# A change to a kernel

A Trainium2 kernel in Tile for eight cores. Each change is traced through the code before it is run; then its result is given, and at the end why.

## The inputs

From the reference program:

~~~python
D_MODEL = 1024
BATCH = 1
SEQ = 1024
DEPTH = 1
GRID_W = 64
MEM_LEN = 256
BRANCH_W = D_MODEL // 2
N_BRANCH = 3
DN_HEADS = 4
DN_HEAD_DIM = BRANCH_W // DN_HEADS
DN_CHUNK = 64
CONV_W = 5
CONV_PAD = CONV_W // 2
ATT_HEADS = 8
ATT_KV_HEADS = 2
ATT_GROUP = ATT_HEADS // ATT_KV_HEADS
ATT_HEAD_DIM = BRANCH_W // ATT_HEADS
ROPE_AXIS_DIM = ATT_HEAD_DIM // 2
ROPE_PAIRS = ROPE_AXIS_DIM // 2
ROPE_THETA = 10000.0
Q_BLOCK = 128
X_HEADS = 4
X_HEAD_DIM = BRANCH_W // X_HEADS
D_FF = 4 * D_MODEL
EPS = 1e-6
DN_QKV_COLS = 3 * BRANCH_W
DN_Z_COLS = BRANCH_W
DN_BETA_COLS = 2 * DN_HEADS
DN_ALPHA_COLS = 2 * DN_HEADS
ATT_Q_COLS = ATT_HEADS * ATT_HEAD_DIM
ATT_KV_COLS = ATT_KV_HEADS * ATT_HEAD_DIM
X_Q_COLS = X_HEADS * X_HEAD_DIM
GATE_COLS = N_BRANCH * D_MODEL
IN_SPLITS = (DN_QKV_COLS, DN_Z_COLS, DN_BETA_COLS, DN_ALPHA_COLS, ATT_Q_COLS, ATT_KV_COLS, ATT_KV_COLS, X_Q_COLS, GATE_COLS)
IN_COLS = sum(IN_SPLITS)
~~~

## The kernel

This version passes the check below. Parts that the changes do not touch are left out, as marked.

~~~python
import numpy as np
import ml_dtypes
import concourse.bass as bass
from concourse import mybir
F32 = mybir.dt.float32
BF = mybir.dt.bfloat16
ACT = mybir.ActivationFunctionType
ALU = mybir.AluOpType
AX = mybir.AxisListType
GROUPS = [list(range(8))]
EPS = 1e-6
def input_shard_spec():
    return {}
def _tables():
    bf = ml_dtypes.bfloat16
    p = np.arange(128)
    eye = np.eye(128, dtype=np.float32)
    rev = eye[::-1].copy()
    le = (p[:, None] <= p[None, :]).astype(np.float32)
    gt = (p[:, None] > p[None, :]).astype(np.float32)
    ones = np.ones((128, 128), np.float32)
    neg = np.where(p[None, :] < p[:, None], -30000.0, 0.0).astype(np.float32)
# ... lines 23 to 28 left out
    cb = np.concatenate([eye, rev, ones, np.tile(neg, (1, 4))] + masks, axis=1).astype(bf)
# ... lines 30 to 37 left out
        ss = np.stack([s, -s], 2).reshape(1024, 64)
# ... lines 39 to 45 left out
def blk(j):
    return slice(j * 128, (j + 1) * 128)
def flat(ap):
    return ap.rearrange("p a b -> p (a b)")
def tri(ap, a):
    return ap.rearrange("p (a b) -> p a b", a=a)
def kernel(tc, ins, outs):
    nc = tc.nc
    out = outs[0]
    x, mem, w_in = ins["x"], ins["mem"], ins["w_in"]
    cb_d, cf_d, rope_d, perm_d, xsel_d, flag_d = [nc.inline_tensor(t, name=n) for t, n in zip(_tables(), ["tcb", "tcf", "trope", "tperm", "txsel", "tflag"])]
    pid = nc.partition_id()
    dr = pid % 2
    hd = pid // 2
    left, right = "left", "right"
    def pool(name, side, **kw):
        with tc.using_default_side(side):
            cm = tc.sbuf_pool(name=name, **kw)
            return cm, cm.__enter__()
    cst_cm, cst = pool("cst", left, bufs=1)
    wst_cm, wst = pool("wst", left, bufs=7)
    p1b_cm, p1b = pool("p1b", right, bufs=1)
    p1a_cm, p1a = pool("p1a", left, bufs=1)
    ps_cm = tc.psum_pool(name="ps", bufs=1)
    ps = ps_cm.__enter__()
    def PB(nm):
        return ps.tile([128, 1024], F32, tag="big", bufs=2, name=nm)
    def PM(nm, dt=F32):
        return ps.tile([128, 512 if dt == F32 else 1024], dt, tag="mm", bufs=3, name=nm)
    def PF(nm, dt=F32):
        return ps.tile([128, 512 if dt == F32 else 1024], dt, tag="fl", bufs=1, name=nm)
    mm = nc.tensor.matmul
    tp = nc.tensor.transpose
    tt = nc.vector.tensor_tensor
    stt = nc.vector.scalar_tensor_tensor
    ts = nc.vector.tensor_scalar
    act = nc.scalar.activation
    gtt = nc.gpsimd.tensor_tensor
    def row8(ap):
        return ap.unsqueeze(1).to_broadcast([128, 8, 128])
    def col(ap, n=8, m=128):
        return ap.unsqueeze(2).to_broadcast([128, n, m])
    perm = cst.tile([128, 128], BF, name="perm")
    nc.sync.dma_start(out=perm[:], in_=perm_d[bass.ds(dr, 1), :, :].rearrange("o p f -> p (o f)"))
    cb = cst.tile([128, 1792], BF, name="cb")
    ident, revI, ones_b = cb[:, 0:128], cb[:, 128:256], cb[:, 256:384]
    neg4 = cb[:, 384:896]
    def lmask(l):
        return cb[:, 896 + 128 * l:1024 + 128 * l]
    rows = p1a.tile([39, 128], BF, name="rows")
    for i, nm in enumerate(("mix_norm_w", "mem_norm_w", "ffn_norm_w")):
        nc.scalar.dma_start(out=rows[8 * i:8 * i + 8, :], in_=ins[nm][0, :].rearrange("(k p) -> k p", p=128))
    for i in range(3):
        nc.gpsimd.dma_start(out=rows[24 + 5 * i:29 + 5 * i, :], in_=ins["dn_conv_w"][0, :, bass.ds(hd * 128 + 512 * i, 128)])
    scal = cst.tile([128, 4], F32, name="scal")
    nc.gpsimd.dma_start(out=scal[:, 1:2], in_=ins["dn_a_log"][0, bass.ds(dr, 1), bass.ds(hd, 1)].to_broadcast([128, 1]))
    nc.gpsimd.dma_start(out=scal[:, 2:3], in_=ins["dn_dt_bias"][0, bass.ds(dr, 1), bass.ds(hd, 1)].to_broadcast([128, 1]))
    nc.gpsimd.dma_start(out=scal[:, 0:1], in_=flag_d[bass.ds(dr, 1), :].to_broadcast([128, 1]))
    qkw = cst.tile([128, 2, 64], F32, name="qkw")
    nc.gpsimd.dma_start(out=qkw[:, 0], in_=ins["q_norm_w"][0:1, :].to_broadcast([128, 64]))
    nc.gpsimd.dma_start(out=qkw[:, 1], in_=ins["k_norm_w"][0:1, :].to_broadcast([128, 64]))
    xts = []
    xbig = [wst.tile([128, 4, 1024], BF, tag="w", name="xt") for _ in range(2)]
    for j in range(8):
        t = xbig[j // 4][:, j % 4]
        nc.sync.dma_start(out=t, in_=x[0, bass.ds((j + dr * (7 - 2 * j)) * 128, 128), :])
        xts.append(t)
        if j == 1:
            nc.sync.dma_start(out=cb[:, 0:384], in_=cb_d[:, 0:384])
    def wcols(c0, n):
        return w_in[0, :, bass.ds(c0, n)].rearrange("(k p) c -> p k c", p=128)
    wqkv = p1a.tile([128, 3, 8, 128], BF, name="wqkv")
    nc.sync.dma_start(out=wqkv[:, 1], in_=wcols(hd * 128 + 512, 128))
    watt = p1a.tile([128, 8, 194], BF, name="watt")
    nc.sync.dma_start(out=watt[:, :, 0:64], in_=wcols(pid * 64 + 2064, 64))
    nc.sync.dma_start(out=watt[:, :, 64:128], in_=wcols((pid // 4) * 64 + 2576, 64))
    nc.sync.dma_start(out=watt[:, :, 128:192], in_=wcols((pid // 4) * 64 + 2704, 64))
    nc.sync.dma_start(out=watt[:, :, 192:193], in_=wcols(dr * 4 + hd + 2048, 1), allow_slow_non_contiguous=True)
    nc.sync.dma_start(out=watt[:, :, 193:194], in_=wcols(dr * 4 + hd + 2056, 1), allow_slow_non_contiguous=True)
    cf = cst.tile([128, 512], F32, name="cf")
    nc.sync.dma_start(out=cf[:], in_=cf_d[:, :])
    U_le, U_gt, ones_f, ident_f = [cf[:, blk(i)] for i in range(4)]
    nc.sync.dma_start(out=wqkv[:, 0], in_=wcols(hd * 128, 128))
    rope = p1a.tile([128, 2, 8, 64], F32, name="rope")
    nc.sync.dma_start(out=rope[:].rearrange("p a b c -> p (a b c)"), in_=rope_d[bass.ds(dr, 1), :, :].rearrange("o p f -> p (o f)"))
    nc.sync.dma_start(out=wqkv[:, 2], in_=wcols(hd * 128 + 1024, 128))
    nc.sync.dma_start(out=cb[:, 384:1792], in_=cb_d[:, 384:1792])
    wxq = p1a.tile([128, 8, 128], BF, name="wxq")
    nc.sync.dma_start(out=wxq[:], in_=wcols(hd * 128 + 2832, 128))
    xown = cst.tile([128, 1024], BF, name="xown")
    nc.sync.dma_start(out=xown[:], in_=x[0, bass.ds(pid * 128, 128), :])
    mts = []
    for j in range(2):
        t = p1b.tile([128, 1024], BF, tag="memt", bufs=2, name="memt")
        nc.sync.dma_start(out=t[:], in_=mem[0, j * 128:(j + 1) * 128, :])
        mts.append(t)
    wkv = p1b.tile([128, 8, 256], BF, name="wkv")
    for a in range(2):
        nc.sync.dma_start(out=wkv[:, :, blk(a)], in_=ins["w_mem_kv"][0, :, bass.ds(hd * 128 + 512 * a, 128)].rearrange("(k p) c -> p k c", p=128))
    xsel = cst.tile([128, 256], BF, name="xsel")
    nc.sync.dma_start(out=xsel[:], in_=xsel_d[bass.ds(pid // 4, 1), :, :].rearrange("o p f -> p (o f)"))
    dnw = cst.tile([128, 128], BF, name="dnw")
    nc.sync.dma_start(out=dnw[:], in_=ins["dn_norm_w"][0:1, :].to_broadcast([128, 128]))
    fnw = cst.tile([128, 1024], BF, name="fnw")
    nc.sync.dma_start(out=fnw[:], in_=ins["final_norm_w"][:].unsqueeze(0).to_broadcast([128, 1024]))
    gch = []
    for c in range(7):
        t = wst.tile([128, 8, 512], BF, tag="w", name="wg")
# ... lines 154 to 157 left out
    for n in (1, 2, 0):
        t = wst.tile([128, 4, 1024], BF, tag="w", name="wb")
# ... lines 160 to 168 left out
    for c in range(2):
        t = wst.tile([128, 4, 1024], BF, tag="w", name="wo")
# ... lines 171 to 173 left out
    def load_up(pl, bufs):
        c = len(wup)
        t = pl.tile([128, 8, 512], BF, tag="w", bufs=bufs, name="wup")
        return wup.append(t), t, ins["w_up"][0, :, c * 512:(c + 1) * 512].rearrange("(k p) c -> p k c", p=128)
    def load_dn(pl, bufs):
        c = len(wdn)
        t = pl.tile([128, 4, 1024], BF, tag="w", bufs=bufs, name="wdn")
        return wdn.append(t), t, ins["w_down"][0, c * 512:(c + 1) * 512, :].rearrange("(k p) c -> p k c", p=128)
    def load(f, pl, bufs, after=None):
        _, t, src = f(pl, bufs)
        if after is not None:
            nc.scalar.copy(t[0:1, 0, 0:1], after)
        nc.sync.dma_start(out=t[:], in_=src)
    for _ in range(2):
        load(load_up, wst, 7)
    Ya = cst.tile([128, 8, 192], BF, name="Ya")
    Yo = cst.tile([128, 8, 128], BF, name="Yo")
    Ra = cst.tile([128, 8, 192], BF, name="Ra")
    Ro = cst.tile([128, 8, 128], BF, name="Ro")
    gT = cst.tile([128, 3, 8, 128], BF, name="gT")
    zs = cst.tile([128, 4, 128], BF, name="zs")
    xoT = cst.tile([128, 8, 128], BF, name="xoT")
    wvec = cst.tile([128, 39], F32, name="wvec")
    wmix, wmem, wffn = wvec[:, 0:8], wvec[:, 8:16], wvec[:, 16:24]
    nhalf = cst.tile([128, 16], F32, name="nhalf")
    nc.gpsimd.memset(nhalf[:], -0.5)
    epsc = cst.tile([128, 1], F32, name="epsc")
    nc.gpsimd.memset(epsc[:], EPS)
    pc = p1a.tile([128, 3, 1028], BF, name="pc")
    nc.gpsimd.memset(pc[:, :, 0:2], 0.0)
    nc.gpsimd.memset(pc[:, :, 1026:1028], 0.0)
    def rsq(o, i, n, scale):
        nc.gpsimd.tensor_scalar(o, i, scale, EPS, ALU.mult, ALU.add)
        gtt(o, o, nhalf[:, 0:n], ALU.pow)
    sm = cst.tile([128, 12, 8], F32, name="sm")
    sp, g, nal, bet, bk2, kbs, vbs = [sm[:, i] for i in range(7)]
    act(nal[:, 0:1], scal[:, 1:2], ACT.Exp)
    ss = cst.tile([128, 16], F32, name="ss")
    rs = cst.tile([128, 16], F32, name="rs")
    def sumsq(t, c, on_act):
        jk = p1a.tile([128, 1024], BF, tag="junk", bufs=2, name="junk")
        if on_act:
            act(jk[:], t, ACT.Square, accum_out=ss[:, c:c + 1])
        else:
            nc.vector.tensor_tensor_reduce(jk[:], t, t, 1.0, 0.0, ALU.mult, ALU.add, ss[:, c:c + 1])
    xT = p1a.tile([128, 8, 1024], BF, name="xT")
    for h in range(2):
        for j in range(4 * h, 4 * h + 4):
            sumsq(xts[j], j, j not in (1, 4))
        for d2 in range(4):
            pt = PM("ptx", BF)
            for dd in range(2):
                d = d2 * 2 + dd
                for j in range(4):
                    tp(pt[:, dd * 512 + j * 128:dd * 512 + j * 128 + 128], xts[4 * h + j][:, blk(d)], perm[:])
            if h == 0 and d2 == 0:
                pw = PF("prow", BF)
                tp(pw[:, 0:39], rows[:], ident[0:39, 0:39])
                nc.vector.tensor_copy(wvec[:], pw[:, 0:39])
            for dd in range(2):
                d = d2 * 2 + dd
                o = xT[:, d, h * 512:(h + 1) * 512]
                i = pt[:, dd * 512:dd * 512 + 512]
                if dd and not (h and d2 == 3):
                    act(o, i, ACT.Copy, scale=wmix[:, d:d + 1])
                else:
                    ts(o, i, wmix[:, d:d + 1], None, ALU.mult)
        rsq(rs[:, 4 * h:4 * h + 4], ss[:, 4 * h:4 * h + 4], 4, 1.0 / 1024)
    permf = p1a.tile([128, 128], F32, name="permf")
    nc.vector.tensor_copy(permf[:], perm[:])
    diag = p1a.tile([128, 3, 5, 128], BF, name="diag")
    weff = cst.tile([128, 3, 5], F32, name="weff")
    wdf = cst.tile([128, 3, 5], F32, name="wdf")
    cw3 = tri(wvec[:, 24:39], 3)
    tt(wdf[:], cw3[:, :, ::-1], cw3, ALU.subtract)
    stt(flat(weff[:]), flat(wdf[:]), scal[:, 0:1], wvec[:, 24:39], ALU.mult, ALU.add)
    dgr = p1a.tile([128, 8, 128], F32, tag="f4", bufs=5, name="dgr")
    for h in range(2):
        sl = slice(4 * h, 4 * h + 4)
        tt(dgr[:, sl], perm[:].unsqueeze(1).to_broadcast([128, 4, 128]), col(rs[:, sl], 4), ALU.mult)
    for i in (1, 0, 2):
        for t in range(5):
            ts(diag[:, i, t], ident, weff[:, i, t:t + 1], None, ALU.mult)
    R = p1a.tile([128, 1024], F32, name="R")
    cvT = p1b.tile([128, 3, 1024], BF, name="cvT")
    qT, kT, vT = cvT[:, 0], cvT[:, 1], cvT[:, 2]
    def qkv_mm(i, h):
        pp = PM("ppq")
        for k in range(8):
            mm(pp[:], wqkv[:, i, k], xT[:, k, h * 512:(h + 1) * 512], start=k == 0, stop=k == 7)
        return pp
    def qkv_ev(i, h, pp):
        tt(pc[:, i, 2 + h * 512:2 + (h + 1) * 512], pp[:], R[:, h * 512:(h + 1) * 512], ALU.mult)
    def conv(i, h):
        pp = PM("ppc")
        for t in range(5):
            mm(pp[:], diag[:, i, t], pc[:, i, t + h * 512:t + h * 512 + 512], start=t == 0, stop=t == 4)
        act(cvT[:, i, h * 512:(h + 1) * 512], pp[:], ACT.Silu)
    kp = [qkv_mm(1, 0), qkv_mm(1, 1)]
    pp = PF("prl")
    mm(pp[:, 0:8], permf[:], rs[:, 0:8], start=True, stop=True)
    rsl = cst.tile([128, 8], F32, name="rsl")
    nc.vector.tensor_copy(rsl[:], pp[:, 0:8])
    for h in range(2):
        pp = PB("prr")
        mm(pp[:, 0:512], ones_f, flat(dgr[:, 4 * h:4 * h + 4]), start=True, stop=True)
        nc.scalar.copy(R[:, h * 512:(h + 1) * 512], pp[:, 0:512])
        qkv_ev(1, h, kp[h])
    pa = p1a.tile([128, 8, 194], F32, name="pa")
    for j2 in range(4):
        pp = PM("ppa")
# ... lines 285 to 288 left out
        for jj in range(2):
            j = j2 * 2 + jj
            act(pa[:, j, :], pp[:, jj * 256:jj * 256 + 194], ACT.Copy, scale=rsl[:, j:j + 1])
    act(sp, pa[:, :, 193], ACT.Softplus, bias=scal[:, 2:3])
    ts(g, sp, nal[:, 0:1], -1.0, ALU.mult, ALU.mult)
    gU = p1a.tile([128, 8, 128], F32, tag="f4", bufs=5, name="gU")
    tt(gU[:], row8(U_le), col(g), ALU.mult)
    qp = [qkv_mm(0, 0), qkv_mm(0, 1)]
    pg = PF("pg")
    mm(pg[:, 0:8], U_le, g, start=True, stop=True)
    mm(pg[:, 8:16], U_gt, g, start=True, stop=True)
    mm(pg[:, 16:24], ones_f, g, start=True, stop=True)
    eg = cst.tile([128, 24], F32, name="eg")
    act(eg[:], pg[:, 0:24], ACT.Exp)
    act(bet, pa[:, :, 192], ACT.Tanh, scale=0.5)
    ts(bet, bet, 0.5, 0.5, ALU.mult, ALU.add)
    DT = p1b.tile([128, 8, 128], BF, name="DT")
    pp = PB("pdt")
    for h in range(2):
        mm(pp[:, h * 512:(h + 1) * 512], U_gt, flat(gU[:, 4 * h:4 * h + 4]), start=True, stop=False)
        mm(pp[:, h * 512:(h + 1) * 512], ident, neg4, start=False, stop=True)
    act(flat(DT[:]), pp[:], ACT.Exp)
    for h in range(2):
        qkv_ev(0, h, qp[h])
    f4 = lambda nm: p1a.tile([128, 8, 2, 64], F32, tag="f4", bufs=5, name=nm)
    cwc, cws, qks, qn = f4("cwc"), f4("cws"), f4("qks"), f4("qn")
    for a, c in enumerate((cwc, cws)):
        for b in range(2):
            gtt(c[:, :, b], rope[:, a], qkw[:, b].unsqueeze(1).to_broadcast([128, 8, 64]), ALU.mult)
    qk = pa[:, :, 0:128].rearrange("p a (b c) -> p a b c", b=2)
    act(qks[:], qk, ACT.Square)
    ssq = cst.tile([128, 16], F32, name="ssq")
    nc.vector.tensor_reduce(ssq[:], qks[:].rearrange("p a b c -> p (a b) c"), AX.X, ALU.add)
    rsq(ssq[:], ssq[:], 16, 1.0 / 64)
    vaug = p1b.tile([128, 8, 65], BF, name="vaug")
# ... lines 324 to 327 left out
    ksq = p1a.tile([128, 1024], BF, tag="sq", bufs=2, name="ksq")
# ... lines 329 to 335 left out
    nn = cst.tile([128, 16], F32, name="nn")
    kth = cst.tile([128, 16], F32, name="kth")
    kq = cst.tile([128, 8], F32, name="kq")
    ts(nn[:, 0:8], pn[:, 0:8], EPS, None, ALU.add)
    nc.vector.reciprocal(kq[:], nn[:, 0:8])
    tt(bk2, bet, kq[:], ALU.mult)
    tt(kbs, bk2, eg[:, 0:8], ALU.mult)
    dgb = p1a.tile([128, 8, 128], BF, tag="sq", bufs=2, name="dgb")
    tt(dgb[:], row8(ident), col(bk2), ALU.mult)
    vp.append(qkv_mm(2, 1))
    qkv_ev(2, 0, vp[0])
    pl = PB("plt")
    for j in range(8):
        mm(pl[:, blk(j)], kT[:, blk(j)], kT[:, blk(j)], start=True, stop=True)
    pb = PB("prb")
    for h in range(2):
        mm(pb[:, h * 512:(h + 1) * 512], ones_b, flat(dgb[:, 4 * h:4 * h + 4]), start=True, stop=True)
    for h in range(2):
        conv(0, h)
    DB = p1a.tile([128, 8, 128], BF, name="DB")
    tt(flat(DB[:]), flat(DT[:]), pb[:], ALU.mult)
    LT = p1b.tile([128, 8, 128], BF, name="LT")
    tt(flat(LT[:]), pl[:], flat(DB[:]), ALU.mult)
    LTm = [p1a.tile([128, 8, 128], BF, tag="sq", bufs=2, name="LTm0")]
    tt(LTm[0][:], LT[:], row8(lmask(0)), ALU.mult)
    TT = p1b.tile([128, 8, 128], BF, name="TT")
    T = p1b.tile([128, 8, 128], BF, name="T")
# ... lines 363 to 371 left out
    xqT = p1b.tile([128, 512], BF, name="xqT")
    pp = PM("pxq")
# ... lines 374 to 377 left out
    for j in range(8):
        tp(pt[:, blk(j)], TT[:, j], ident)
    nc.scalar.copy(flat(T[:]), pt[:])
    qr = p1a.tile([128, 16, 64], BF, name="qr")
    hx = "p a b (x h c) -> p (a b x) h c"
    o5 = qr[:].rearrange("p a (x h c) -> p (a x) h c", x=2, h=2)
    t5 = qks[:].rearrange(hx, x=2, h=2)
    s5 = qn[:].rearrange(hx, x=2, h=2)
    for hh in range(2):
        tt(o5[:, :, hh], t5[:, :, hh], s5[:, :, 1 - hh], ALU.add)
    act(p1a.tile([128, 1024], BF, tag="junk", bufs=2, name="junk")[:], xown[:], ACT.Square, accum_out=ss[:, 10:11])
    for j in range(2):
        act(p1a.tile([128, 1024], BF, tag="junk", bufs=2, name="junk")[:], mts[j][:], ACT.Square, accum_out=ss[:, 8 + j:9 + j])
    rsq(rs[:, 8:11], ss[:, 8:11], 3, 1.0 / 1024)
    aqT = p1b.tile([65, 1024], BF, name="aqT")
    akT = p1b.tile([65, 1024], BF, name="akT")
    nc.gpsimd.memset(akT[64:65, :], 1.0)
    for b, dst in ((0, aqT), (1, akT)):
        pt = PM("pta", BF)
        for j in range(8):
            tp(pt[0:64, blk(j)], qr[:, 2 * j + b], ident)
        nc.scalar.copy(dst[0:64, :], pt[0:64, :])
    p1a_cm.__exit__(None, None, None)
    wup_cm, wupp = pool("wup", left, bufs=2, reuse_waits="tile")
    for _ in range(2):
        load(load_up, wupp, 2)
    p1d_cm, p1d = pool("p1d", right, bufs=1, reuse_waits="tile")
    p1c_cm, p1c = pool("p1c", right, bufs=1, reuse_waits="tile")
    def T2(nm, dt=BF, shape=(128, 8, 128)):
        return p1c.tile(list(shape), dt, tag="b2", bufs=4, name=nm)
    def T4(nm, dt=BF, shape=(128, 8, 256)):
        return p1c.tile(list(shape), dt, tag="b4", bufs=5, name=nm)
    xo, hTo = T2("xo", shape=(128, 1024)), p1d.tile([128, 8, 128], BF, name="hTo")
    def own_units():
        ts(xo[:], xown[:], rs[:, 10:11], None, ALU.mult)
        pt = PF("pto", BF)
        for d in range(8):
            tp(pt[:, blk(d)], xo[:, blk(d)], ident)
        tt(hTo[:], tri(pt[:], 8), col(wmix), ALU.mult)
        yield
        for c in range(7):
            pp = PF("pgt")
            if c == 0:
                for k in range(8):
                    mm(pp[:], hTo[:, k], gch[c][:, k], start=k == 0, stop=k == 7)
                zt = p1d.tile([128, 512], BF, name="zt")
# ... lines 424 to 441 left out
    mT = p1d.tile([128, 8, 256], BF, name="mT")
    dgm = p1d.tile([128, 2, 128], F32, name="dgm")
    Rm = p1d.tile([128, 256], F32, name="Rm")
    mkT = p1d.tile([128, 256], BF, name="mkT")
    mv = p1d.tile([128, 2, 129], BF, name="mv")
    xm = cst.tile([128, 4], F32, name="xm")
    dxm = p1d.tile([128, 4, 128], BF, name="dxm")
    pxT = p1d.tile([128, 2, 512], BF, name="pxT")
    dv = nc.vector.partition_id() % 2
    def mem_units():
# ... lines 452 to 461 left out
        pp = PF("prm")
# ... lines 463 to 465 left out
        pp = PF("pmk")
# ... lines 467 to 470 left out
        pp = PF("pmv")
# ... lines 472 to 477 left out
        pp = PB("pxs")
# ... lines 479 to 486 left out
        pp = PB("pxt")
# ... lines 488 to 497 left out
        rec = cst.tile([128, 4], F32, tag="rec", bufs=2, name="rec")
# ... lines 499 to 502 left out
    mx = cst.tile([128, 8], F32, name="mx")
    dmx = p1d.tile([128, 8, 128], BF, name="dmx")
    def att_units():
# ... lines 506 to 512 left out
        for h in range(2):
# ... lines 514 to 517 left out
            for k2 in range(4):
# ... lines 519 to 521 left out
                pT = p1d.tile([128, 2, 512], BF, tag="pT", bufs=5, name="pT")
# ... lines 523 to 531 left out
            rec = cst.tile([128, 4], F32, tag="rec", bufs=2, name="rec")
# ... lines 533 to 536 left out
            yield
    gens = {"own": own_units(), "mem": mem_units(), "att": att_units()}
    def fill(*names):
        for n in names:
            next(gens[n], None)
    def drain(n):
        for _ in gens[n]:
            pass
    for l in range(1, 7):
        m = p1c.tile([128, 8, 128], BF, tag="ltm", bufs=6, name="LTm")
        (nc.vector if l < 3 else nc.gpsimd).tensor_tensor(m[:], LT[:], row8(lmask(l)), ALU.mult)
        LTm.append(m)
    qsq = T2("qsq", shape=(128, 1024))
    tt(qsq[:], qT, qT, ALU.mult)
    ATK, vk, qI = T4("ATK"), T4("vk"), T4("qI")
    egd = T2("egd")
    nP2 = [T2("nP") for _ in range(2)]
    def side_work(n):
        if n == 0:
            pq = PF("pnq")
            for j in range(8):
                mm(pq[:, j:j + 1], qsq[:, blk(j)], ones_b[:, 0:1], start=True, stop=True)
            ts(nn[:, 8:16], pq[:, 0:8], EPS, 128.0, ALU.add, ALU.mult)
            gtt(kth[:], nn[:], nhalf[:], ALU.pow)
            gtt(vbs, bet, kth[:, 0:8], ALU.mult)
        if n == 1:
            pp = PB("pat")
            for j in range(8):
                mm(pp[:, blk(j)], kT[:, blk(j)], qT[:, blk(j)], start=True, stop=True)
            tt(ATK[:, :, 0:128], tri(pp[:], 8), DT[:], ALU.mult)
        if n == 2:
            pt = PM("ptk", BF)
            for j in range(8):
                tp(pt[:, blk(j)], kT[:, blk(j)], ident)
            p3 = tri(pt[:], 8)
            tt(vk[:, :, 128:256], p3, col(kbs), ALU.mult)
            for j in range(8):
                act(ATK[:, j, 128:256], p3[:, j], ACT.Copy, scale=eg[:, 8 + j:9 + j])
        if n == 3:
            pt = PM("ptv", BF)
            for j in range(8):
                tp(pt[:, blk(j)], vT[:, blk(j)], ident)
            for j in range(8):
                act(vk[:, j, 0:128], pt[:, blk(j)], ACT.Copy, scale=vbs[:, j:j + 1])
            gtt(qI[:, :, 128:256], row8(ident), col(eg[:, 16:24]), ALU.mult)
        if n == 4:
            tt(egd[:], row8(ident), col(eg[:, 0:8]), ALU.mult)
            pp = PB("pre")
            for h in range(2):
                mm(pp[:, h * 512:(h + 1) * 512], ones_b, flat(egd[:, 4 * h:4 * h + 4]), start=True, stop=True)
            tt(qI[:, :, 0:128], tri(pp[:], 8), tri(qT, 8), ALU.mult)
    def halves(t, h, b):
        v = flat(t[:, 4 * h:4 * h + 4]).rearrange("p (m t b) -> p t m b", t=2, b=b)
        return v[:, 0], v[:, 1]
    def pview(ap, b):
        return ap.rearrange("p (m b) -> p m b", b=b)
    fill("own")
    plan = [("own", "own"), ("own", "own"), ("own", "mem"), ("own", "mem"), ("own", "mem"), ("own", "mem"), ("own", "mem"), ("own", "own"), ("own", "own"), ("own", "own"), ("own",), ()]
    for l in range(1, 7):
        b = 1 << l
        nP = nP2[l % 2]
        for h in range(2):
            nc.gpsimd.memset(halves(nP, h, b)[1], 0.0)
        for h in range(2):
            pp = PM("pinv")
            for j in range(4):
                src = T[:, 4 * h + j].rearrange("p (m t b) -> p t m b", t=2, b=b)[:, 0]
                mm(pp[:, j * 64:j * 64 + 64], LTm[l][:, 4 * h + j], src, start=True, stop=True)
            nc.scalar.mul(halves(nP, h, b)[0], pview(pp[:, 0:256], b), -1.0)
        fill(*plan[2 * l - 2])
        for h in range(2):
            if l < 6:
                p3 = PM("pinv3")
                for j in range(4):
                    src = nP[:, 4 * h + j].rearrange("p (m t b) -> p t m b", t=2, b=b)[:, 0]
                    mm(p3[:, j * 64:j * 64 + 64], TT[:, 4 * h + j], src, start=True, stop=True)
                e = halves(T, h, b)[0]
                tt(e, pview(p3[:, 0:256], b), e, ALU.add)
            p3 = PM("pinv2")
            for j in range(4):
                src = TT[:, 4 * h + j].rearrange("p (m t b) -> p t m b", t=2, b=b)[:, 1]
                mm(p3[:, j * 64:j * 64 + 64], nP[:, 4 * h + j], src, start=True, stop=True)
            e = halves(TT, h, b)[1]
            tt(e, pview(p3[:, 0:256], b), e, ALU.add)
        side_work(l - 1)
        fill(*plan[2 * l - 1])
    uw, QM = T4("uw"), T4("QM")
    S = T2("S")
    def do_uw(j2):
        pp = PM("puw")
        for jj in range(2):
            j = 2 * j2 + jj
            mm(pp[:, jj * 256:jj * 256 + 256], TT[:, j], vk[:, j], start=True, stop=True)
        nc.scalar.copy(flat(uw[:, 2 * j2:2 * j2 + 2]), pp[:])
    def do_qm(j2):
        pp = PM("pqm")
        for jj in range(2):
            j = 2 * j2 + jj
            mm(pp[:, jj * 256:jj * 256 + 256], uw[:, j, 128:256], ATK[:, j], start=True, stop=True)
        tt(flat(QM[:, 2 * j2:2 * j2 + 2]), flat(qI[:, 2 * j2:2 * j2 + 2]), pp[:], ALU.subtract)
    def scan(j):
        if j < 7:
            pp = PM("psc")
            mm(pp[:, 0:128], ATK[:, j, 128:256], uw[:, j, 0:128], start=True, stop=j == 0)
            if j:
                mm(pp[:, 0:128], QM[:, j, 128:256], S[:, j], start=False, stop=True)
            nc.scalar.copy(S[:, j + 1], pp[:, 0:128])
        po = PF("po")
        mm(po[:, 0:128], ATK[:, j, 0:128], uw[:, j, 0:128], start=True, stop=j == 0)
        if j:
            mm(po[:, 0:128], QM[:, j, 0:128], S[:, j], start=False, stop=True)
        ts(Yo[:, bass.ds(dv * (7 - 2 * j) + j, 1), :], po[:, 0:128].unsqueeze(1), kth[:, 8 + j:9 + j], None, ALU.mult)
    do_uw(0)
    do_uw(1)
    fill("att")
    do_qm(0)
    do_uw(2)
    do_qm(1)
    scan(0)
    fill("att")
    do_uw(3)
    scan(1)
    do_qm(2)
    fill("att")
    scan(2)
    do_qm(3)
    for j in range(3, 8):
        scan(j)
        fill("att")
    with tc.collective(replica_groups=GROUPS, shared_outs=[Ro[:]], sems=1, stream="o") as cc:
        (recv,) = cc.sems
        inc = cc.remote_dma_broadcast_einops(Ro[:], Yo[:], remote_sem=recv, rearrange="R p S f -> S p R f")
        cc.wait_inc(recv, inc, acquire=[Ro[:]])
    p1c_cm.__exit__(None, None, None)
    wu2_cm, wu2 = pool("wu2", left, bufs=1, reuse_waits="tile")
    drain("own")
    sq0 = cst.tile([128, 1], F32, name="sq0")
    for _ in range(3):
        fill("att", "mem")
    drain("mem")
    fill("att")
    fill("att")
    fill("att")
    pdn = PM("pdn")
    mm(pdn[:], ident, Ro[:, 0:8:2, :], start=True, stop=False)
    mm(pdn[:], revI, Ro[:, 1:8:2, :], start=False, stop=True)
    osq = p1d.tile([128, 128], F32, name="osq")
    so = cst.tile([128, 8], F32, name="so")
    for h in range(4):
        act(osq[:], pdn[:, blk(h)], ACT.Square, accum_out=so[:, h:h + 1])
    yz = p1d.tile([128, 4, 128], F32, name="yz")
    tt(flat(yz[:]), pdn[:], flat(zs[:]), ALU.mult)
    rsq(so[:, 4:8], so[:, 0:4], 4, 1.0 / 128)
    yd = p1d.tile([128, 4, 128], BF, name="yd")
    tt(yd[:], yz[:], col(so[:, 4:8], 4), ALU.mult)
    for _ in range(2):
        load(load_up, wu2, 5, Ro[0:1, 0, 0:1])
    load(load_up, wu2, 5)
    drain("att")
    with tc.collective(replica_groups=GROUPS, shared_outs=[Ra[:]], sems=1, stream="a") as cc:
        (recv,) = cc.sems
        inc = cc.remote_dma_broadcast_einops(Ra[:], Ya[:], remote_sem=recv, rearrange="R p S f -> S p R f")
        cc.wait_inc(recv, inc, acquire=[Ra[:]])
    act(sq0[:], epsc[:], ACT.Sqrt)
    pt = PM("ptd", BF)
    for h in range(4):
        tp(pt[:, blk(h)], yd[:, h], ident)
    ydT = cst.tile([128, 4, 128], BF, name="ydT")
    nc.scalar.copy(flat(ydT[:]), pt[:, 0:512])
    acc = cst.tile([128, 1024], F32, name="acc")
    def branch(n, yT, last=None):
        for h in range(2):
            pp = PM("pbr")
            for d in range(4):
                for k in range(4):
                    mm(pp[:, blk(d)], wbr[n][:, k, blk(4 * h + d)], yT[:, k], start=k == 0, stop=k == 3)
            last(h, flat(gT[:, n, 4 * h:4 * h + 4]), pp)
    def first(h, gt, pp):
        stt(acc[:, h * 512:(h + 1) * 512], gt, 1.0, pp[:], ALU.add, ALU.mult)
# ... lines 716 to 719 left out
    pp = PM("pyt")
# ... lines 721 to 723 left out
    yaT = p2.tile([128, 4, 128], BF, name="yaT")
# ... lines 725 to 728 left out
    for _ in range(6):
        load(load_dn, wst, 7)
    pp = PM("pyx")
# ... lines 732 to 734 left out
    yxT = p2.tile([128, 4, 128], BF, name="yxT")
    nc.vector.tensor_copy(flat(yxT[:]), pp[:])
    mgT = p2.tile([128, 8, 128], BF, name="mgT")
    def tmp():
        return p2.tile([128, 512], F32, tag="tmp", bufs=3, name="tmp")
    def second(h, gt, pp):
        cs = slice(h * 512, (h + 1) * 512)
        t = tmp()
        stt(t[:], gt, 1.0, pp[:], ALU.add, ALU.mult)
        tt(acc[:, cs], t[:], acc[:, cs], ALU.add)
    def third(h, gt, pp):
        t = tmp()
        stt(t[:], gt, 1.0, pp[:], ALU.add, ALU.mult)
        tt(flat(mgT[:, 4 * h:4 * h + 4]), t[:], acc[:, h * 512:(h + 1) * 512], ALU.add)
    branch(1, yaT, second)
    branch(2, yxT, third)
    x2T = p2.tile([128, 8, 128], F32, name="x2T")
    hfT = p2.tile([128, 8, 128], BF, name="hfT")
    x2h = p2.tile([128, 8, 128], BF, name="x2h")
    x2l = p2.tile([128, 8, 128], BF, name="x2l")
    x2s = p2.tile([128, 8, 128], BF, name="x2s")
# ... lines 756 to 767 left out
    hid = p2.tile([128, 32, 128], BF, name="hid")
    x2 = p2.tile([128, 1024], F32, name="x2")
    s2 = p2.tile([128, 10], F32, name="s2")
    for c in range(8):
        pp = PM("pup")
# ... lines 773 to 775 left out
        rl = p2.tile([128, 512], F32, tag="tmp", bufs=3, name="rl")
        act(rl[:], pp[:], ACT.Relu)
        tt(flat(hid[:, 4 * c:4 * c + 4]), rl[:], rl[:], ALU.mult)
        if c in (3, 4):
            h = c - 3
            pr = PF("pres")
            for d in range(4):
                mm(pr[:, blk(d)], x2h[:, 4 * h + d], ident, start=True, stop=False)
                mm(pr[:, blk(d)], x2l[:, 4 * h + d], ident, start=False, stop=True)
            nc.vector.tensor_copy(x2[:, h * 512:(h + 1) * 512], pr[:])
        if c == 5:
            pr = PF("pss")
            for d in range(8):
                mm(pr[:, 0:1], x2s[:, d], ones_b[:, 0:1], start=d == 0, stop=d == 7)
            ts(s2[:, 1:2], pr[:, 0:1], 1.0 / 1024, EPS, ALU.mult, ALU.add)
            nc.vector.reciprocal(s2[:, 2:3], s2[:, 1:2])
    cuts = [(0, 512), (512, 832), (832, 1024)]
    x3 = p2.tile([128, 1024], F32, name="x3")
    yo = p2.tile([128, 1024], BF, name="yo")
    j3 = p2.tile([128, 512], BF, name="j3")
    evr = p2.tile([128, 8, 1], F32, name="evr")
    r3 = p2.tile([128, 2], F32, name="r3")
    parts = []
    for n, (a, b) in enumerate(cuts):
        pd = PM("pdown")
# ... lines 801 to 805 left out
        e = wu2.tile([128, 8, b - a], BF, tag="w", bufs=5, name="ev%d" % n)
# ... lines 807 to 811 left out
        with tc.collective(replica_groups=GROUPS, shared_outs=[e[:]], sems=1, stream="f%d" % n) as cc:
            (recv,) = cc.sems
            inc = cc.remote_dma_broadcast_einops(e[:], yo[:, a:b], remote_sem=recv, repeat="R p f -> S p R f")
            cc.wait_inc(recv, inc, acquire=[e[:]])
    with tc.collective(replica_groups=GROUPS, shared_outs=[evr[:]], sems=1, stream="fr") as cc:
        (recv,) = cc.sems
        inc = cc.remote_dma_broadcast_einops(evr[:], r3[:, 1:2], remote_sem=recv, repeat="R p f -> S p R f")
        cc.wait_inc(recv, inc, acquire=[evr[:]])
    of = out[0].rearrange("(r p) f -> p r f", p=128)
    for n, (a, b) in enumerate(cuts):
        e = parts[n]
        for q in range(2):
            for r in range(4 * q, 4 * q + 4):
                if r % 4 == 3 or (n == 0 and r % 4 == 1):
                    act(e[:, r], e[:, r], ACT.Copy, scale=evr[:, r, 0:1])
                else:
                    ts(e[:, r], e[:, r], evr[:, r, 0:1], None, ALU.mult)
            nc.sync.dma_start(out=of[:, 4 * q:4 * q + 4, a:b], in_=e[:, 4 * q:4 * q + 4])
    p2_cm.__exit__(None, None, None)
    wu2_cm.__exit__(None, None, None)
    wup_cm.__exit__(None, None, None)
    ps_cm.__exit__(None, None, None)
    wst_cm.__exit__(None, None, None)
    cst_cm.__exit__(None, None, None)
~~~

## The check

Each version is built for the chip and then run in the instruction-level simulator with its race detector on. The run must end, and the outputs must be finite and agree with the reference within bounds. A version can fail by a data race, a semaphore race, a deadlock, NaN or inf, wrong values, a read of memory that it has not written, or a refusal by the build. The simulator fills memory that was never written with NaN and refuses most reads of bytes that still belong to an earlier tile. Tile gives a tile its slot at its first write; tiles of one tag take their slots in the order in which the code first writes them, while other ready work may be reordered; a deadlock over slots is found when the kernel is built.

## Change 1, to the kernel above

~~~diff
--- before.py
+++ after.py
@@ -97,10 +97,11 @@
         nc.scalar.dma_start(out=rows[8 * i:8 * i + 8, :], in_=ins[nm][0, :].rearrange("(k p) -> k p", p=128))
     for i in range(3):
         nc.gpsimd.dma_start(out=rows[24 + 5 * i:29 + 5 * i, :], in_=ins["dn_conv_w"][0, :, bass.ds(hd * 128 + 512 * i, 128)])
+    scb = cst.tile([128, 2], BF, name="scb")
     scal = cst.tile([128, 4], F32, name="scal")
-    nc.gpsimd.dma_start(out=scal[:, 1:2], in_=ins["dn_a_log"][0, bass.ds(dr, 1), bass.ds(hd, 1)].to_broadcast([128, 1]))
-    nc.gpsimd.dma_start(out=scal[:, 2:3], in_=ins["dn_dt_bias"][0, bass.ds(dr, 1), bass.ds(hd, 1)].to_broadcast([128, 1]))
-    nc.gpsimd.dma_start(out=scal[:, 0:1], in_=flag_d[bass.ds(dr, 1), :].to_broadcast([128, 1]))
+    nc.scalar.dma_start(out=scb[:, 0:1], in_=ins["dn_a_log"][0, bass.ds(dr, 1), bass.ds(hd, 1)].to_broadcast([128, 1]))
+    nc.scalar.dma_start(out=scb[:, 1:2], in_=ins["dn_dt_bias"][0, bass.ds(dr, 1), bass.ds(hd, 1)].to_broadcast([128, 1]))
+    nc.scalar.dma_start(out=scal[:, 0:1], in_=flag_d[bass.ds(dr, 1), :].to_broadcast([128, 1]))
     qkw = cst.tile([128, 2, 64], F32, name="qkw")
     nc.gpsimd.dma_start(out=qkw[:, 0], in_=ins["q_norm_w"][0:1, :].to_broadcast([128, 64]))
     nc.gpsimd.dma_start(out=qkw[:, 1], in_=ins["k_norm_w"][0:1, :].to_broadcast([128, 64]))
@@ -114,14 +115,14 @@
             nc.sync.dma_start(out=cb[:, 0:384], in_=cb_d[:, 0:384])
     def wcols(c0, n):
         return w_in[0, :, bass.ds(c0, n)].rearrange("(k p) c -> p k c", p=128)
-    wqkv = p1a.tile([128, 3, 8, 128], BF, name="wqkv")
-    nc.sync.dma_start(out=wqkv[:, 1], in_=wcols(hd * 128 + 512, 128))
     watt = p1a.tile([128, 8, 194], BF, name="watt")
     nc.sync.dma_start(out=watt[:, :, 0:64], in_=wcols(pid * 64 + 2064, 64))
     nc.sync.dma_start(out=watt[:, :, 64:128], in_=wcols((pid // 4) * 64 + 2576, 64))
     nc.sync.dma_start(out=watt[:, :, 128:192], in_=wcols((pid // 4) * 64 + 2704, 64))
     nc.sync.dma_start(out=watt[:, :, 192:193], in_=wcols(dr * 4 + hd + 2048, 1), allow_slow_non_contiguous=True)
     nc.sync.dma_start(out=watt[:, :, 193:194], in_=wcols(dr * 4 + hd + 2056, 1), allow_slow_non_contiguous=True)
+    wqkv = p1a.tile([128, 3, 8, 128], BF, name="wqkv")
+    nc.sync.dma_start(out=wqkv[:, 1], in_=wcols(hd * 128 + 512, 128))
     cf = cst.tile([128, 512], F32, name="cf")
     nc.sync.dma_start(out=cf[:], in_=cf_d[:, :])
     U_le, U_gt, ones_f, ident_f = [cf[:, blk(i)] for i in range(4)]
@@ -207,6 +208,7 @@
         gtt(o, o, nhalf[:, 0:n], ALU.pow)
     sm = cst.tile([128, 12, 8], F32, name="sm")
     sp, g, nal, bet, bk2, kbs, vbs = [sm[:, i] for i in range(7)]
+    nc.vector.tensor_copy(scal[:, 1:3], scb[:])
     act(nal[:, 0:1], scal[:, 1:2], ACT.Exp)
     ss = cst.tile([128, 16], F32, name="ss")
     rs = cst.tile([128, 16], F32, name="rs")
@@ -218,8 +220,6 @@
             nc.vector.tensor_tensor_reduce(jk[:], t, t, 1.0, 0.0, ALU.mult, ALU.add, ss[:, c:c + 1])
     xT = p1a.tile([128, 8, 1024], BF, name="xT")
     for h in range(2):
-        for j in range(4 * h, 4 * h + 4):
-            sumsq(xts[j], j, j not in (1, 4))
         for d2 in range(4):
             pt = PM("ptx", BF)
             for dd in range(2):
@@ -234,26 +234,19 @@
                 d = d2 * 2 + dd
                 o = xT[:, d, h * 512:(h + 1) * 512]
                 i = pt[:, dd * 512:dd * 512 + 512]
-                if dd and not (h and d2 == 3):
+                if dd and d2 in (1, 3):
                     act(o, i, ACT.Copy, scale=wmix[:, d:d + 1])
                 else:
                     ts(o, i, wmix[:, d:d + 1], None, ALU.mult)
+        for j in range(4 * h, 4 * h + 4):
+            sumsq(xts[j], j, True)
         rsq(rs[:, 4 * h:4 * h + 4], ss[:, 4 * h:4 * h + 4], 4, 1.0 / 1024)
     permf = p1a.tile([128, 128], F32, name="permf")
     nc.vector.tensor_copy(permf[:], perm[:])
-    diag = p1a.tile([128, 3, 5, 128], BF, name="diag")
-    weff = cst.tile([128, 3, 5], F32, name="weff")
-    wdf = cst.tile([128, 3, 5], F32, name="wdf")
-    cw3 = tri(wvec[:, 24:39], 3)
-    tt(wdf[:], cw3[:, :, ::-1], cw3, ALU.subtract)
-    stt(flat(weff[:]), flat(wdf[:]), scal[:, 0:1], wvec[:, 24:39], ALU.mult, ALU.add)
     dgr = p1a.tile([128, 8, 128], F32, tag="f4", bufs=5, name="dgr")
     for h in range(2):
         sl = slice(4 * h, 4 * h + 4)
         tt(dgr[:, sl], perm[:].unsqueeze(1).to_broadcast([128, 4, 128]), col(rs[:, sl], 4), ALU.mult)
-    for i in (1, 0, 2):
-        for t in range(5):
-            ts(diag[:, i, t], ident, weff[:, i, t:t + 1], None, ALU.mult)
     R = p1a.tile([128, 1024], F32, name="R")
     cvT = p1b.tile([128, 3, 1024], BF, name="cvT")
     qT, kT, vT = cvT[:, 0], cvT[:, 1], cvT[:, 2]
@@ -269,16 +262,10 @@
         for t in range(5):
             mm(pp[:], diag[:, i, t], pc[:, i, t + h * 512:t + h * 512 + 512], start=t == 0, stop=t == 4)
         act(cvT[:, i, h * 512:(h + 1) * 512], pp[:], ACT.Silu)
-    kp = [qkv_mm(1, 0), qkv_mm(1, 1)]
     pp = PF("prl")
     mm(pp[:, 0:8], permf[:], rs[:, 0:8], start=True, stop=True)
     rsl = cst.tile([128, 8], F32, name="rsl")
     nc.vector.tensor_copy(rsl[:], pp[:, 0:8])
-    for h in range(2):
-        pp = PB("prr")
-        mm(pp[:, 0:512], ones_f, flat(dgr[:, 4 * h:4 * h + 4]), start=True, stop=True)
-        nc.scalar.copy(R[:, h * 512:(h + 1) * 512], pp[:, 0:512])
-        qkv_ev(1, h, kp[h])
     pa = p1a.tile([128, 8, 194], F32, name="pa")
     for j2 in range(4):
         pp = PM("ppa")
@@ -289,25 +276,42 @@
         for jj in range(2):
             j = j2 * 2 + jj
             act(pa[:, j, :], pp[:, jj * 256:jj * 256 + 194], ACT.Copy, scale=rsl[:, j:j + 1])
+    diag = p1a.tile([128, 3, 5, 128], BF, name="diag")
+    weff = cst.tile([128, 3, 5], F32, name="weff")
+    wdf = cst.tile([128, 3, 5], F32, name="wdf")
+    cw3 = tri(wvec[:, 24:39], 3)
+    tt(wdf[:], cw3[:, :, ::-1], cw3, ALU.subtract)
+    stt(flat(weff[:]), flat(wdf[:]), scal[:, 0:1], wvec[:, 24:39], ALU.mult, ALU.add)
+    for i in (1, 0, 2):
+        for t in range(5):
+            ts(diag[:, i, t], ident, weff[:, i, t:t + 1], None, ALU.mult)
+    kp = []
+    for h in range(2):
+        pp = PB("prr")
+        mm(pp[:, 0:512], ones_f, flat(dgr[:, 4 * h:4 * h + 4]), start=True, stop=True)
+        nc.vector.tensor_copy(R[:, h * 512:(h + 1) * 512], pp[:, 0:512])
     act(sp, pa[:, :, 193], ACT.Softplus, bias=scal[:, 2:3])
     ts(g, sp, nal[:, 0:1], -1.0, ALU.mult, ALU.mult)
     gU = p1a.tile([128, 8, 128], F32, tag="f4", bufs=5, name="gU")
     tt(gU[:], row8(U_le), col(g), ALU.mult)
-    qp = [qkv_mm(0, 0), qkv_mm(0, 1)]
+    for h in range(2):
+        kp.append(qkv_mm(1, h))
+        qkv_ev(1, h, kp[h])
     pg = PF("pg")
     mm(pg[:, 0:8], U_le, g, start=True, stop=True)
     mm(pg[:, 8:16], U_gt, g, start=True, stop=True)
     mm(pg[:, 16:24], ones_f, g, start=True, stop=True)
+    DT = p1b.tile([128, 8, 128], BF, name="DT")
+    pp = PB("pdt")
+    for h in range(2):
+        mm(pp[:, h * 512:(h + 1) * 512], U_gt, flat(gU[:, 4 * h:4 * h + 4]), start=True, stop=False)
+        mm(pp[:, h * 512:(h + 1) * 512], ident, neg4, start=False, stop=True)
     eg = cst.tile([128, 24], F32, name="eg")
     act(eg[:], pg[:, 0:24], ACT.Exp)
     act(bet, pa[:, :, 192], ACT.Tanh, scale=0.5)
     ts(bet, bet, 0.5, 0.5, ALU.mult, ALU.add)
-    DT = p1b.tile([128, 8, 128], BF, name="DT")
-    pp = PB("pdt")
-    for h in range(2):
-        mm(pp[:, h * 512:(h + 1) * 512], U_gt, flat(gU[:, 4 * h:4 * h + 4]), start=True, stop=False)
-        mm(pp[:, h * 512:(h + 1) * 512], ident, neg4, start=False, stop=True)
     act(flat(DT[:]), pp[:], ACT.Exp)
+    qp = [qkv_mm(0, 0), qkv_mm(0, 1)]
     for h in range(2):
         qkv_ev(0, h, qp[h])
     f4 = lambda nm: p1a.tile([128, 8, 2, 64], F32, tag="f4", bufs=5, name=nm)
@@ -339,6 +343,8 @@
     ts(nn[:, 0:8], pn[:, 0:8], EPS, None, ALU.add)
     nc.vector.reciprocal(kq[:], nn[:, 0:8])
     tt(bk2, bet, kq[:], ALU.mult)
+    gtt(kth[:, 0:8], nn[:, 0:8], nhalf[:, 0:8], ALU.pow)
+    gtt(vbs, bet, kth[:, 0:8], ALU.mult)
     tt(kbs, bk2, eg[:, 0:8], ALU.mult)
     dgb = p1a.tile([128, 8, 128], BF, tag="sq", bufs=2, name="dgb")
     tt(dgb[:], row8(ident), col(bk2), ALU.mult)
@@ -385,9 +391,9 @@
     s5 = qn[:].rearrange(hx, x=2, h=2)
     for hh in range(2):
         tt(o5[:, :, hh], t5[:, :, hh], s5[:, :, 1 - hh], ALU.add)
-    act(p1a.tile([128, 1024], BF, tag="junk", bufs=2, name="junk")[:], xown[:], ACT.Square, accum_out=ss[:, 10:11])
+    nc.vector.tensor_tensor_reduce(p1a.tile([128, 1024], BF, tag="junk", bufs=2, name="junk")[:], xown[:], xown[:], 1.0, 0.0, ALU.mult, ALU.add, ss[:, 10:11])
     for j in range(2):
-        act(p1a.tile([128, 1024], BF, tag="junk", bufs=2, name="junk")[:], mts[j][:], ACT.Square, accum_out=ss[:, 8 + j:9 + j])
+        nc.vector.tensor_tensor_reduce(p1a.tile([128, 1024], BF, tag="junk", bufs=2, name="junk")[:], mts[j][:], mts[j][:], 1.0, 0.0, ALU.mult, ALU.add, ss[:, 8 + j:9 + j])
     rsq(rs[:, 8:11], ss[:, 8:11], 3, 1.0 / 1024)
     aqT = p1b.tile([65, 1024], BF, name="aqT")
     akT = p1b.tile([65, 1024], BF, name="akT")
@@ -404,7 +410,7 @@
     p1d_cm, p1d = pool("p1d", right, bufs=1, reuse_waits="tile")
     p1c_cm, p1c = pool("p1c", right, bufs=1, reuse_waits="tile")
     def T2(nm, dt=BF, shape=(128, 8, 128)):
-        return p1c.tile(list(shape), dt, tag="b2", bufs=4, name=nm)
+        return p1c.tile(list(shape), dt, tag="b2", bufs=5, name=nm)
     def T4(nm, dt=BF, shape=(128, 8, 256)):
         return p1c.tile(list(shape), dt, tag="b4", bufs=5, name=nm)
     xo, hTo = T2("xo", shape=(128, 1024)), p1d.tile([128, 8, 128], BF, name="hTo")
@@ -542,23 +548,36 @@
     def drain(n):
         for _ in gens[n]:
             pass
+    nP2 = [T2("nP") for _ in range(3)]
+    def halves(t, h, b):
+        v = flat(t[:, 4 * h:4 * h + 4]).rearrange("p (m t b) -> p t m b", t=2, b=b)
+        return v[:, 0], v[:, 1]
+    def pview(ap, b):
+        return ap.rearrange("p (m b) -> p m b", b=b)
+    def zero_odd(l):
+        for h in range(2):
+            nc.gpsimd.memset(halves(nP2[l % 3], h, 1 << l)[1], 0.0)
+    for l in range(1, 4):
+        zero_odd(l)
     for l in range(1, 7):
         m = p1c.tile([128, 8, 128], BF, tag="ltm", bufs=6, name="LTm")
-        (nc.vector if l < 3 else nc.gpsimd).tensor_tensor(m[:], LT[:], row8(lmask(l)), ALU.mult)
+        if l < 4:
+            tt(m[:], LT[:], row8(lmask(l)), ALU.mult)
+        else:
+            for h in range(2):
+                gtt(m[:, 4 * h:4 * h + 4], LT[:, 4 * h:4 * h + 4], lmask(l).unsqueeze(1).to_broadcast([128, 4, 128]), ALU.mult)
         LTm.append(m)
     qsq = T2("qsq", shape=(128, 1024))
     tt(qsq[:], qT, qT, ALU.mult)
     ATK, vk, qI = T4("ATK"), T4("vk"), T4("qI")
     egd = T2("egd")
-    nP2 = [T2("nP") for _ in range(2)]
     def side_work(n):
         if n == 0:
             pq = PF("pnq")
             for j in range(8):
                 mm(pq[:, j:j + 1], qsq[:, blk(j)], ones_b[:, 0:1], start=True, stop=True)
             ts(nn[:, 8:16], pq[:, 0:8], EPS, 128.0, ALU.add, ALU.mult)
-            gtt(kth[:], nn[:], nhalf[:], ALU.pow)
-            gtt(vbs, bet, kth[:, 0:8], ALU.mult)
+            gtt(kth[:, 8:16], nn[:, 8:16], nhalf[:, 8:16], ALU.pow)
         if n == 1:
             pp = PB("pat")
             for j in range(8):
@@ -585,25 +604,15 @@
             for h in range(2):
                 mm(pp[:, h * 512:(h + 1) * 512], ones_b, flat(egd[:, 4 * h:4 * h + 4]), start=True, stop=True)
             tt(qI[:, :, 0:128], tri(pp[:], 8), tri(qT, 8), ALU.mult)
-    def halves(t, h, b):
-        v = flat(t[:, 4 * h:4 * h + 4]).rearrange("p (m t b) -> p t m b", t=2, b=b)
-        return v[:, 0], v[:, 1]
-    def pview(ap, b):
-        return ap.rearrange("p (m b) -> p m b", b=b)
-    fill("own")
-    plan = [("own", "own"), ("own", "own"), ("own", "mem"), ("own", "mem"), ("own", "mem"), ("own", "mem"), ("own", "mem"), ("own", "own"), ("own", "own"), ("own", "own"), ("own",), ()]
     for l in range(1, 7):
         b = 1 << l
-        nP = nP2[l % 2]
-        for h in range(2):
-            nc.gpsimd.memset(halves(nP, h, b)[1], 0.0)
+        nP = nP2[l % 3]
         for h in range(2):
             pp = PM("pinv")
             for j in range(4):
                 src = T[:, 4 * h + j].rearrange("p (m t b) -> p t m b", t=2, b=b)[:, 0]
                 mm(pp[:, j * 64:j * 64 + 64], LTm[l][:, 4 * h + j], src, start=True, stop=True)
             nc.scalar.mul(halves(nP, h, b)[0], pview(pp[:, 0:256], b), -1.0)
-        fill(*plan[2 * l - 2])
         for h in range(2):
             if l < 6:
                 p3 = PM("pinv3")
@@ -618,8 +627,9 @@
                 mm(p3[:, j * 64:j * 64 + 64], nP[:, 4 * h + j], src, start=True, stop=True)
             e = halves(TT, h, b)[1]
             tt(e, pview(p3[:, 0:256], b), e, ALU.add)
+        if l < 4:
+            zero_odd(l + 3)
         side_work(l - 1)
-        fill(*plan[2 * l - 1])
     uw, QM = T4("uw"), T4("QM")
     S = T2("S")
     def do_uw(j2):
@@ -648,35 +658,28 @@
         ts(Yo[:, bass.ds(dv * (7 - 2 * j) + j, 1), :], po[:, 0:128].unsqueeze(1), kth[:, 8 + j:9 + j], None, ALU.mult)
     do_uw(0)
     do_uw(1)
-    fill("att")
     do_qm(0)
     do_uw(2)
+    scan(0)
     do_qm(1)
-    scan(0)
-    fill("att")
+    scan(1)
     do_uw(3)
-    scan(1)
+    scan(2)
     do_qm(2)
-    fill("att")
-    scan(2)
+    scan(3)
     do_qm(3)
-    for j in range(3, 8):
+    for j in range(4, 8):
         scan(j)
-        fill("att")
     with tc.collective(replica_groups=GROUPS, shared_outs=[Ro[:]], sems=1, stream="o") as cc:
         (recv,) = cc.sems
         inc = cc.remote_dma_broadcast_einops(Ro[:], Yo[:], remote_sem=recv, rearrange="R p S f -> S p R f")
         cc.wait_inc(recv, inc, acquire=[Ro[:]])
     p1c_cm.__exit__(None, None, None)
     wu2_cm, wu2 = pool("wu2", left, bufs=1, reuse_waits="tile")
-    drain("own")
     sq0 = cst.tile([128, 1], F32, name="sq0")
-    for _ in range(3):
-        fill("att", "mem")
-    drain("mem")
-    fill("att")
-    fill("att")
-    fill("att")
+    fill("own", "own")
+    for _ in range(8):
+        fill("att", "mem", "own")
     pdn = PM("pdn")
     mm(pdn[:], ident, Ro[:, 0:8:2, :], start=True, stop=False)
     mm(pdn[:], revI, Ro[:, 1:8:2, :], start=False, stop=True)
@@ -692,12 +695,13 @@
     for _ in range(2):
         load(load_up, wu2, 5, Ro[0:1, 0, 0:1])
     load(load_up, wu2, 5)
+    drain("mem")
     drain("att")
     with tc.collective(replica_groups=GROUPS, shared_outs=[Ra[:]], sems=1, stream="a") as cc:
         (recv,) = cc.sems
         inc = cc.remote_dma_broadcast_einops(Ra[:], Ya[:], remote_sem=recv, rearrange="R p S f -> S p R f")
         cc.wait_inc(recv, inc, acquire=[Ra[:]])
-    act(sq0[:], epsc[:], ACT.Sqrt)
+    drain("own")
     pt = PM("ptd", BF)
     for h in range(4):
         tp(pt[:, blk(h)], yd[:, h], ident)
@@ -789,7 +793,8 @@
                 mm(pr[:, 0:1], x2s[:, d], ones_b[:, 0:1], start=d == 0, stop=d == 7)
             ts(s2[:, 1:2], pr[:, 0:1], 1.0 / 1024, EPS, ALU.mult, ALU.add)
             nc.vector.reciprocal(s2[:, 2:3], s2[:, 1:2])
-    cuts = [(0, 512), (512, 832), (832, 1024)]
+            act(sq0[:], s2[:, 1:2], ACT.Sqrt)
+    cuts = [(0, 512), (512, 768), (768, 1024)]
     x3 = p2.tile([128, 1024], F32, name="x3")
     yo = p2.tile([128, 1024], BF, name="yo")
     j3 = p2.tile([128, 512], BF, name="j3")
@@ -818,15 +823,16 @@
         inc = cc.remote_dma_broadcast_einops(evr[:], r3[:, 1:2], remote_sem=recv, repeat="R p f -> S p R f")
         cc.wait_inc(recv, inc, acquire=[evr[:]])
     of = out[0].rearrange("(r p) f -> p r f", p=128)
-    for n, (a, b) in enumerate(cuts):
-        e = parts[n]
-        for q in range(2):
-            for r in range(4 * q, 4 * q + 4):
-                if r % 4 == 3 or (n == 0 and r % 4 == 1):
-                    act(e[:, r], e[:, r], ACT.Copy, scale=evr[:, r, 0:1])
+    fin = [wst.tile([128, 4, 1024], BF, tag="w", name="fin") for _ in range(2)]
+    for q in range(4):
+        for r in (2 * q, 2 * q + 1):
+            for n, (a, b) in enumerate(cuts):
+                o = fin[q // 2][:, r % 4, a:b]
+                if (r % 2 == 0) == (n == 0):
+                    act(o, parts[n][:, r], ACT.Copy, scale=evr[:, r, 0:1])
                 else:
-                    ts(e[:, r], e[:, r], evr[:, r, 0:1], None, ALU.mult)
-            nc.sync.dma_start(out=of[:, 4 * q:4 * q + 4, a:b], in_=e[:, 4 * q:4 * q + 4])
+                    ts(o, parts[n][:, r], evr[:, r, 0:1], None, ALU.mult)
+        nc.sync.dma_start(out=of[:, 2 * q:2 * q + 2, :], in_=fin[q // 2][:, 2 * (q % 2):2 * (q % 2) + 2])
     p2_cm.__exit__(None, None, None)
     wu2_cm.__exit__(None, None, None)
     wup_cm.__exit__(None, None, None)
~~~

### Trace

**Step 1. Hunks in order.**
- `scb` (cst, BF, 2 columns) is new; three small DMAs move from gpsimd to scalar.
- `wqkv` moves behind `watt`.
- `tensor_copy(scal[:, 1:3], scb[:])` is added before `nal`.
- `sumsq` moves after the transposes, all on ScalarE; evictions are redistributed.
- `diag`/`weff`/`wdf`, `kp`, `prr`, `pdt` and `qp` move (PM, PB, tag f4).
- The pow on `kth` is split into columns 0:8 and 8:16.
- Three squares move from `act` to VectorE.
- Tag b2 goes from 4 to 5 slots; `nP2` from 2 to 3 tiles, zeroed ahead by `zero_odd`.
- `fill("own")`, `plan` and the fills in the inverse and scan loops go; scan order changes.
- `fill("own", "own")` and eight rounds of att, mem, own follow the "o" collective.
- `sq0` moves; `cuts` become 512/256/256; `fin` (two wst tiles) takes the output.

**Step 2. Small DMAs.** Are the queues and types legal? The Trainium skill's DMA page lets only the gpsimd path cast. `scb` is BF, and other inputs such as `x` and `dn_norm_w` already go to BF tiles on sync. `flag_d` goes to F32 `scal[:, 0:1]`; its dtype lies in the left-out part of `_tables`, so that point stays open. `scal[:, 1:3]` is written by the copy before `act(nal[:, 0:1], scal[:, 1:2], ACT.Exp)`, and column 0 by its DMA before `stt(...scal[:, 0:1]...)`.

**Step 3. Phase one.** `rsq(rs[:, 4*h:...])` still follows the four `sumsq` calls of its half. `wvec` is written at h=0, d2=0, before any scaling. `dgr` reads `perm` and `rs`, both written. `rsl` precedes `pa`. `diag` is written before the first conv that the printed code can reach, since `pc[:, 1]` is only filled by the later `qkv_ev(1, h, kp[h])`.

**Step 4. PSUM rotation in phase one.** PB order is prr(0), prr(1), pdt on 2 slots: pdt waits for the `tensor_copy` of prr(0), which is earlier. Is `pp` overwritten between pdt and `act(flat(DT[:]), pp[:], ACT.Exp)`? The lines between are eg, bet and `ts(bet...)`; `qkv_mm` has its own local `pp`. It is not. PM: each kp is evicted before the next is made, and qp takes two of three slots. Tag f4: dgr, gU, cwc, cws, qks, qn on 5 slots; qn reuses dgr, last read by the prr matmuls, earlier.

**Step 5. kth and the squares.** `nn[:, 0:8]` is written by `ts(nn[:, 0:8], pn[:, 0:8], ...)` before the first pow, and `nn[:, 8:16]` in side_work(0) before the second. `vbs` is read in side_work(3). The three reduces read two SBUF operands and write `ss[:, 8:11]` before `rsq`. Every column has its writer.

**Step 6. nP rotation.** Indices are `l % 3`: `zero_odd(1..3)` zero tiles 1, 2, 0. At l=1 tile 1 is used, then `zero_odd(4)` zeroes the odd halves of tile 1 for b=16; the `nc.scalar.mul` at l=4 fills the even halves. l=3 uses tile 0, then `zero_odd(6)`. l=6 uses tile 0 with b=64, l>=4 zeroes nothing further. Each level has both halves written.

**Step 7. Scan order.** do_uw(0), do_uw(1), do_qm(0), do_uw(2), scan(0), do_qm(1), scan(1), do_uw(3), scan(2), do_qm(2), scan(3), do_qm(3), scan(4). scan(1) reads QM[1] from do_qm(0); scan(3) needs QM[3] from do_qm(1), uw[3] from do_uw(1); scan(4) needs QM[4], do_qm(2); scan(6) needs do_qm(3). S[j+1] is written by scan(j). All inputs precede.

**Step 8. Space.** Printed tiles, padded to 32 bytes: cst about 37344, wst 57344, wup 16384; right side p1b 28704, p1d 29216, p1c 10240+20480+12288=43008. The sum is about 212000 against about 208 KiB. The 2048 bytes from the fifth b2 slot leave about 1 KB. Tiles on left-out lines would count too, so this is tight but not shown to overflow.

**Step 9. Who first writes `xo`, and when?** `xo, hTo = T2("xo", shape=(128, 1024)), p1d.tile(...)`: `xo` is a p1c tile, `hTo` a p1d tile. Its only printed write is `ts(xo[:], xown[:], rs[:, 10:11], None, ALU.mult)`, the first statement of `own_units`, run by the first `next`. Before the change that was `fill("own")` ahead of the inverse, inside p1c's life. That line and every `own` in `plan` are gone. The first remaining call is `fill("own", "own")`, and the lines above it are:

`p1c_cm.__exit__(None, None, None)`
`wu2_cm, wu2 = pool("wu2", left, bufs=1, reuse_waits="tile")`

So `xo` has no slot when p1c closes. Its first write, and the eight `tp(pt[:, blk(d)], xo[:, blk(d)], ident)` reads, come after the closing.

**Step 10. Could an earlier fill or a spare slot save it?** No printed line between `gens = {...}` and the exit calls `next` on any generator now: the inverse loop, side_work and scans have none. In tag b2 the first writes are nP2[1], nP2[2], nP2[0], qsq, egd, S: six on 5 slots, `xo` seventh. Slots come free, but the pool that owns them is closed. By step 8's sums wu2 spans left bytes 111072 to 152032 with its 5 slots, while p1c spanned about 112064 to 155072, so the same bytes are handed to the `load_up(wu2...)` tiles. An `xo` there would have no valid owner.

**Step 11. Remaining places.** mem and att write p1d, cst and PSUM in their printed tiles, p1d still open. `zs` is read by `tt(flat(yz[:]), pdn[:], flat(zs[:]), ALU.mult)` after ten own steps, with its write on left-out lines. `drain("mem")` and `drain("att")` precede the "a" collective. `sq0` reads `s2[:, 1:2]` just written. `fin`: q=0 writes rows 0,1 of fin[0], q=3 rows 2,3 of fin[1]; the DMA slice `2 * (q % 2)` matches, and the three cuts cover 1024 columns.

**Step 12. Forecast.** The fault that is met on every schedule is step 9: a p1c tile first written after p1c is closed. It is met while the program is traced and slots are given, before any simulation, so a builder refusal is the likeliest form. A slot deadlock, or access to bytes owned by wu2 tiles, are the other forms. The narrow space and the flag's dtype are only possible faults, and both would also be refusals.

Verdict before the run: the build refuses it (chance of passing: 9 in 100).

### Result

The version passed the check.

## Why change 1 passed

A near version was refused by the build:

~~~text
ValueError: only gpsimd can initiate dmas that cast (dtypes that differ, or float32r to float32r), but attempted to cast in_=AP(tensor=DRamTensorHandle(name='dn_a_log', shape=VecI64([1, 2, 4]), dtype=dt.bfloat16, base_partition=0, manual_sbuf_range=None, manual_base_name=None, donated_from=None), offset=RuntimeValue(val=BinaryOp(left=RuntimeValue(val=BinaryOp(left=RuntimeValue(val=BinaryOp(left=RuntimeValue(val=RegisterHandles(handles=(RegisterHandle(name="Pool_tmp_partition_id_94", engine=Pool), RegisterHandle(name="Activation_tmp_partition_id_94", engine=Activation), RegisterHandle(name="PE_tmp_partition_id_94", engine=PE), RegisterHandle(name="DVE_tmp_partition_id_94", engine=DVE), Regist [cut]
~~~

From that version to this one:

~~~diff
--- before.py
+++ after.py
@@ -98,7 +98,8 @@
     for i in range(3):
         nc.gpsimd.dma_start(out=rows[24 + 5 * i:29 + 5 * i, :], in_=ins["dn_conv_w"][0, :, bass.ds(hd * 128 + 512 * i, 128)])
+    scb = cst.tile([128, 2], BF, name="scb")
     scal = cst.tile([128, 4], F32, name="scal")
-    nc.scalar.dma_start(out=scal[:, 1:2], in_=ins["dn_a_log"][0, bass.ds(dr, 1), bass.ds(hd, 1)].to_broadcast([128, 1]))
-    nc.scalar.dma_start(out=scal[:, 2:3], in_=ins["dn_dt_bias"][0, bass.ds(dr, 1), bass.ds(hd, 1)].to_broadcast([128, 1]))
+    nc.scalar.dma_start(out=scb[:, 0:1], in_=ins["dn_a_log"][0, bass.ds(dr, 1), bass.ds(hd, 1)].to_broadcast([128, 1]))
+    nc.scalar.dma_start(out=scb[:, 1:2], in_=ins["dn_dt_bias"][0, bass.ds(dr, 1), bass.ds(hd, 1)].to_broadcast([128, 1]))
     nc.scalar.dma_start(out=scal[:, 0:1], in_=flag_d[bass.ds(dr, 1), :].to_broadcast([128, 1]))
     qkw = cst.tile([128, 2, 64], F32, name="qkw")
@@ -208,4 +209,5 @@
     sm = cst.tile([128, 12, 8], F32, name="sm")
     sp, g, nal, bet, bk2, kbs, vbs = [sm[:, i] for i in range(7)]
+    nc.vector.tensor_copy(scal[:, 1:3], scb[:])
     act(nal[:, 0:1], scal[:, 1:2], ACT.Exp)
     ss = cst.tile([128, 16], F32, name="ss")
~~~

The place that could most easily have broken is the move of three small loads from gpsimd to scalar. The message gives the input's type: `dn_a_log` is `dt.bfloat16`, and it states the rule that "only gpsimd can initiate dmas that cast". The Trainium skill's DMA page says the same: a cast during DMA is for the gpsimd path only.

The near version sent that bfloat16 input on `nc.scalar` straight into `scal`, which is `F32`, and the build refused it. This version lands both values in `scb = cst.tile([128, 2], BF, name="scb")`, so the types agree and nothing is cast. `nc.vector.tensor_copy(scal[:, 1:3], scb[:])` widens them on VectorE, before `act(nal[:, 0:1], scal[:, 1:2], ACT.Exp)` and `bias=scal[:, 2:3]` read them. `scal[:, 0:1]` keeps its direct load from `flag_d`; since the build accepts it, it casts nothing.

The late first write of `xo` is no fault, as the run shows. The printed code does not show by what mechanism a tile of `p1c` is still served after `p1c_cm.__exit__`; likely the tile declared before the exit keeps its claim, and later users of the bytes wait for it.

On a chip. No chip run of this version is shown, and a pass in the simulator leaves that open.

The trace in hindsight. Steps 10 and 12 went wrong. Step 9 is right that `xo` is first written after `p1c_cm.__exit__(None, None, None)`. Step 10's "the pool that owns them is closed", with "no valid owner", was assumed: no printed line and no rule says that a tile declared before the exit loses its right to a slot then. Scheduling is done on leaving the TileContext, so the place of the exit in the trace settles nothing alone. The declaration `xo, hTo = T2("xo", ...)` stands before the exit; this should have kept the point open instead of deciding the forecast. Step 12 and the verdict build on it: the late write is called a fault "met on every schedule", found while the program is traced, although slots are given in scheduling. The passing run contradicts both.

Step 10 also calls `xo` seventh in tag b2: nP three times, qsq, egd, S, then `xo` is seven, so the count holds. Step 2 named the cast rule and the BF tile correctly but did not weigh it as the riskiest change.

To carry over. When a load moves from gpsimd to the scalar or sync queue, compare the source's dtype with the destination tile's, and see that a compute copy does any widening before the first read. A first write placed after a pool's exit is not by itself a refusal.
